# A change to a kernel

A Trainium2 kernel in raw Bass. Each change is traced through the code before it is run; then its result is given, and at the end why.

## The inputs

From the reference program:

~~~python
D_MODEL = 1024
BATCH = 1
SEQ = 128
DEPTH = 2
DEC_BATCH = 1
DEC_SEQ = 256
PAST_LEN = 128
GRID_W = 64
N_Q_HEADS = 8
N_KV_HEADS = 2
GQA_GROUP = N_Q_HEADS // N_KV_HEADS
HEAD_DIM = 64
AXIS_DIM = HEAD_DIM // 2
ATTN_WIDTH = N_Q_HEADS * HEAD_DIM
KV_WIDTH = N_KV_HEADS * HEAD_DIM
ROPE_THETA = 10000.0
Q_BLOCK = 128
HGRN_HEADS = 4
HGRN_K = 128
HGRN_V = 128
HGRN_WIDTH = HGRN_HEADS * HGRN_K
HGRN_CHUNK = 64
N_EXPERTS = 16
N_GROUPS = 4
EXPERTS_PER_GROUP = N_EXPERTS // N_GROUPS
TOP_K = 2
D_FF = 512
EPS = 1e-6
IN_WIDTHS = (ATTN_WIDTH, KV_WIDTH, KV_WIDTH, HGRN_WIDTH, HGRN_WIDTH, HGRN_WIDTH, HGRN_WIDTH, HGRN_WIDTH, D_MODEL, D_MODEL)
IN_COLS = ATTN_WIDTH + 2 * KV_WIDTH + 5 * HGRN_WIDTH + 2 * D_MODEL
kernel_name = 'hybrid_gqa_hgrn2_moe_diffusion_step'
F32 = jnp.float32
_drawn_inputs = setup_inputs
def setup_inputs(seed: int = 0) -> dict:
    key = jax.random.key(seed)
    ks = jax.random.split(key, 32)
    def nrm(k, shape, scale=1.0):
        return jax.random.normal(k, shape, F32) * scale
    return {
        'x_prompt': nrm(ks[0], (BATCH, SEQ, D_MODEL)),
        'x_sample': nrm(ks[1], (DEC_BATCH, DEC_SEQ, D_MODEL)),
        'cache_k': nrm(ks[2], (DEC_BATCH, DEPTH, N_KV_HEADS, PAST_LEN, HEAD_DIM)),
        'cache_v': nrm(ks[3], (DEC_BATCH, DEPTH, N_KV_HEADS, PAST_LEN, HEAD_DIM)),
        'state_fwd': nrm(ks[4], (DEC_BATCH, DEPTH, HGRN_HEADS, HGRN_K, HGRN_V), 0.5),
        'state_bwd': nrm(ks[5], (DEC_BATCH, DEPTH, HGRN_HEADS, HGRN_K, HGRN_V), 0.5),
        'c': nrm(ks[6], (DEC_BATCH, D_MODEL)),
        'c_ctx': nrm(ks[7], (D_MODEL,)),
        'norm1_w': 1.0 + nrm(ks[8], (DEPTH, D_MODEL), 0.02),
        'norm2_w': 1.0 + nrm(ks[9], (DEPTH, D_MODEL), 0.02),
        'w_mod': nrm(ks[10], (DEPTH, D_MODEL, 6 * D_MODEL), 0.5 * D_MODEL ** -0.5),
        'b_mod': nrm(ks[11], (DEPTH, 6 * D_MODEL), 0.02),
        'w_in': nrm(ks[12], (DEPTH, D_MODEL, IN_COLS), D_MODEL ** -0.5),
        'q_norm_w': 1.0 + nrm(ks[13], (DEPTH, HEAD_DIM), 0.02),
        'k_norm_w': 1.0 + nrm(ks[14], (DEPTH, HEAD_DIM), 0.02),
        'hgrn_lb_fwd': 1.0 + nrm(ks[15], (DEPTH, HGRN_WIDTH), 0.1),
        'hgrn_lb_bwd': 1.0 + nrm(ks[16], (DEPTH, HGRN_WIDTH), 0.1),
        'hgrn_norm_w': 1.0 + nrm(ks[17], (DEPTH, HGRN_V), 0.02),
        'w_br_attn': nrm(ks[18], (DEPTH, ATTN_WIDTH, D_MODEL), ATTN_WIDTH ** -0.5),
        'w_br_hgrn': nrm(ks[19], (DEPTH, HGRN_WIDTH, D_MODEL), HGRN_WIDTH ** -0.5),
        'w_out': nrm(ks[20], (DEPTH, D_MODEL, D_MODEL), D_MODEL ** -0.5),
        'w_router': nrm(ks[21], (D_MODEL, N_EXPERTS), D_MODEL ** -0.5),
        'b_router': nrm(ks[22], (N_EXPERTS,), 0.01),
        'w_exp_gate': nrm(ks[23], (DEPTH, N_EXPERTS, D_MODEL, D_FF), D_MODEL ** -0.5),
        'w_exp_up': nrm(ks[24], (DEPTH, N_EXPERTS, D_MODEL, D_FF), D_MODEL ** -0.5),
        'w_exp_down': nrm(ks[25], (DEPTH, N_EXPERTS, D_FF, D_MODEL), D_FF ** -0.5),
    }
def setup_inputs(seed=0):
    import zlib
    import numpy as np
    out = dict(_drawn_inputs(seed))
    spreads = {}
    factors = {'cache_k': 3.142,
     'state_fwd': 8.0,
     'state_bwd': 8.0,
     'norm1_w': 2.798,
     'q_norm_w': 8.0,
     'k_norm_w': 2.86,
     'hgrn_norm_w': 4.239}
    for name, (base, spread) in spreads.items():
        noise = np.random.default_rng([zlib.crc32(name.encode()), seed]).standard_normal(out[name].shape)
        drawn = base * np.exp(spread * noise) if base else spread * noise
        out[name] = __import__('jax').numpy.asarray(drawn.astype(out[name].dtype))
    for name, factor in factors.items():
        out[name] = (out[name] * factor).astype(out[name].dtype)
    return out
~~~

## The kernel

This version passes the check below. Parts that the changes do not touch are left out, as marked.

~~~python
from contextlib import ExitStack
import numpy as np
import concourse.bass as bass
from concourse import mybir
F32 = mybir.dt.float32
I32 = mybir.dt.int32
U8 = mybir.dt.uint8
ALU = mybir.AluOpType
ACT = mybir.ActivationFunctionType
AX = mybir.AxisListType
P = 128
D = 1024
KC = D // P
NT = 3
TOK = NT * P
DEPTH = 2
# ... lines 17 to 19 left out
NE, NG, EPG = 16, 4, 4
FF = 512
BLK = 64
# ... lines 23 to 25 left out
MAX_EXTRA = 12
YROWS = (NE + MAX_EXTRA) * BLK
XROWS = YROWS + BLK
FAR = 10000.0
NLOAD = NE - 2
XS = [len(range(s, NE, 3)) for s in (3, 4, 2)]
IDLE_TURN = 7
YS = [(NE + 1 - b) // 3 for b in range(3)]
MODS = 12
# ... lines 35 to 81 left out
def unit_slots(L):
# ... lines 83 to 85 left out
        held[s] = GROUP_NO[L, last_group(u)]
        slots.append(s)
# ... lines 88 to 94 stand in the diff
ATT_STEPS = 4 * NT
ATT_AT = {g: k for k, g in enumerate([("hq", 3)] + [("ff", h) for h in range(HH)] + [("fb", h) for h in range(HH)]
# ... lines 97 to 103 left out
Y0 = 16 * (MAX_EXTRA * BLK // P) // 3
V0 = 3
# ... lines 106 to 117 left out
    for cnd in range(2):
# ... lines 119 to 135 left out
def build(nc, a, o):
    y_prompt, y_sample, new_k, new_v, new_sf, new_sb = o
    mod_scr = nc.dram_tensor("mod_scr", [DEPTH, MODS, 2, 512], F32, kind="Internal").ap()
    part_scr = nc.dram_tensor("part_scr", [2, 4, 2, 512], F32, kind="Internal").ap()
    y_scr = nc.dram_tensor("y_scr", [YROWS, D], F32, kind="Internal").ap()
    x_scr = nc.dram_tensor("x_scr", [XROWS, D], F32, kind="Internal").ap()
    with ExitStack() as ctx:
        def sb(name, shape, dt=F32):
            return ctx.enter_context(nc.sbuf_tensor(name, shape, dt))
        def sem(name):
            return ctx.enter_context(nc.semaphore(name))
# ... lines 147 to 149 left out
        hT_gen = sb("hT_gen", [P, KC * TOK + 9240])
        modb = sb("modb", [P, 3, 2, D])
# ... lines 152 to 154 left out
        gen = hT_gen[:, KC * TOK:KC * TOK + 9240]
# ... lines 156 to 176 left out
        half = sb("half", [P, 16])
# ... lines 178 to 184 left out
        S = ring[:, 4:6, :].rearrange("p a b -> p (a b)")
        Q = S[:, 0:1536].rearrange("p (t c) -> p t c", t=NT)
        sg = Q
# ... lines 188 to 196 left out
        MB = modb[:, 0:2].rearrange("p a b c -> p (a b c)")
# ... lines 198 to 204 left out
        Cflat = [gen[:, 4608:6156], gen[:, 6156:7704]]
        Cs = [c.rearrange("p (s t) -> p s t", s=SEG) for c in Cflat]
        v_rows = gen[:, 7704:9240].rearrange("p (t c) -> p t c", t=NT)
# ... lines 208 to 212 left out
        mergedS = gen[:, 4608:4608 + KC * TOK].rearrange("p (j t) -> p j t", j=KC)
        gs = gen[:, 2560:3328].rearrange("p (b t) -> p b t", b=2)
        wo_tmp = gen[:, 3328:4352].rearrange("p (b c) -> p b c", b=2)
        weights = [ring[:, s, :] for s in range(6)] + [MB, hT_gen[:, 0:4096], rows_nw[:, :]]
        off = [4096 - KC * TOK]
        def g(n):
            off[0] += n
# ... lines 220 to 242 stand in the diff
        pG = [ctx.enter_context(nc.psum_tensor(f"pG{i}", [P, 512], F32)) for i in range(2)]
        pS = ctx.enter_context(nc.psum_tensor("pS", [P, 2, 512], F32))
# ... lines 245 to 250 stand in the diff
        cst_ready = sem("cst_ready")
# ... lines 252 to 258 left out
        mod_stored = sem("mod_stored")
# ... lines 260 to 263 left out
        mc_evac = sem("mc_evac")
        y_scaled = sem("y_scaled")
        mods_in = sem("mods_in")
        gate_in = sem("gate_in")
        sq_done = sem("sq_done")
        ms_done = sem("ms_done")
        rstd_done = sem("rstd_done")
        h_ready = sem("h_ready")
# ... lines 272 to 326 left out
        x_mid = sem("x_mid")
# ... lines 328 to 339 left out
        x_got = [sem(f"x_got{b}") for b in range(3)]
        xo_first = sem("xo_first")
        xo_got = sem("xo_got")
        e_xTp = sem("e_xTp")
        e_xT = sem("e_xT")
        e_gate = sem("e_gate")
        e_up = sem("e_up")
# ... lines 347 to 350 left out
        e_down = sem("e_down")
        e_y = sem("e_y")
        e_ydma = [sem(f"e_ydma{b}") for b in range(3)]
        v_pe = sem("v_pe")
# ... lines 355 to 369 left out
        def loads_before(L, s):
            return sum(SLOT_LOADS[l][s] + EXPERT_LOADS[s] for l in range(L))
        def landed_n(L, name):
            n = UNIT_NO[L][name]
            s = UNIT_SLOT[L][n]
# ... lines 375 to 380 stand in the diff
            "mod": lambda L, i: (mod_evac, i + 1),
# ... lines 382 to 399 left out
        def bc(ap, shape, axis):
            return ap.unsqueeze(axis).broadcast_to(shape)
        @block.sync
        def _(sp):
# ... lines 404 to 410 left out
            ov = sp.alloc_register("sp_further")
            sp.reg_mov(ov, 0)
            def unit(L, name):
                s = UNIT_SLOT[L][UNIT_NO[L][name]]
                kind, i = name
                dst = ring[:, s, :].rearrange("p (k n) -> p k n", k=KC)
                if kind == "mod":
                    c0 = 512 * (i % MODS)
                    src = a["w_mod"][i // MODS].rearrange("(k p) n -> p k n", p=P)[:, :, c0:c0 + 512]
                elif kind == "wba" or kind == "wbh":
                    dst = ring[:, s, :].rearrange("p (k n) -> p k n", k=4)
                    src = a["w_br_attn" if kind == "wba" else "w_br_hgrn"][L].rearrange("(k p) n -> p k n", p=P)
                elif kind == "wo":
                    src = a["w_out"][L].rearrange("(k p) n -> p k n", p=P)[:, :, 512 * i:512 * (i + 1)]
                else:
                    width = 256 if kind == "kv" else 512
                    c0 = COL0[name]
# ... lines 428 to 441 stand in the diff
                count_further(e)
                sp.wait_ge(v_pe, sp.snap(ov) * 4 + (V0 - 2 if gate_and_up else V0))
            for L in range(DEPTH):
                for n, name in enumerate(MIX_UNITS[L]):
                    if n >= MIX_SLOTS:
                        sp.wait_ge(group, gno(L, last_group(MIX_UNITS[L][held_before(L, n)])) + 1)
                    elif L > 0:
                        if n == 0:
                            sp.wait_ge(e_down, L * NE - 2)
                            further_done(NE - 3)
                        if n == 1:
                            sp.wait_ge(e_down, L * NE)
                            count_further(NE - 2)
                            further_done(NE - 1)
                            sp.wait_ge(yg_in[NT - 1], 32 * L)
                    unit(L, name)
                    if (L, name) == (0, ("ff", 0)):
                        sp.wait_ge(zeroed, 1)
                        for i, r in enumerate(range(NE * BLK, YROWS, P)):
                            sp.dma_start(y_scr[r:r + P, :].rearrange("p (a c) -> p a c", a=4),
                                         bc(zeros, [P, 4, 256], 1)).then_inc((*e_ydma[0:2], v_dma)[i % 3], 16)
                        sp.dma_start(y_scr[(NE - 1) * BLK:NE * BLK, :].rearrange("p (a c) -> p a c", a=4),
                                     bc(zeros[0:BLK, :], [BLK, 4, 256], 1)).then_inc(x_zero, 16)
                        for r in range(0, XROWS - BLK, P):
                            sp.dma_start(x_scr[r:r + P, :].rearrange("p (a c) -> p a c", a=4),
                                         bc(zeros, [P, 4, 256], 1)).then_inc(x_zero, 16)
                        sp.dma_start(x_scr[XROWS - BLK:XROWS, :].rearrange("p (a c) -> p a c", a=4),
                                     bc(zeros[0:BLK, :], [BLK, 4, 256], 1)).then_inc(x_zero, 16)
                for slot in FIRST_EXPERTS[L]:
                    if slot < MIX_SLOTS:
                        last = max(n for n in range(NU[L]) if UNIT_SLOT[L][n] == slot)
                        sp.wait_ge(group, gno(L, last_group(MIX_UNITS[L][last])) + 1)
                    elif slot == MIX_SLOTS:
                        sp.wait_ge(o_T, NT * (L + 1))
                        if L == 0:
# ... lines 477 to 512 stand in the diff
                sp.wait_ge(x_done, NT * (DEPTH - 1) + t + 1)
# ... lines 514 to 518 left out
        def _(pool):
# ... lines 520 to 526 left out
            def load_mod(L, v, dst, s):
                for cnd in range(2):
                    src = bc(mod_scr[L, 2 * v:2 * v + 2, cnd, :], [P, 2, 512], 0)
                    pool.dma_start(modb[:, dst, cnd, :].rearrange("p (a n) -> p a n", a=2), src).then_inc(s, 16)
            def mean_root(s, n, stat0, width, done):
                pool.wait_ge(s, n)
                return pool.tensor_tensor(stat[:, stat0:stat0 + width], stat[:, stat0:stat0 + width],
                                          half[:, 0:width], ALU.pow).then_inc(done, 1)
# ... lines 535 to 537 left out
            for L in range(DEPTH):
                for t in range(NT):
                    mean_root(ms_done, 2 * NT * L + t + 1, t, 1, rstd_done)
                if L == 0:
                    pool.wait_ge(landed[3], 16)
                    for n, (dst, name, w) in enumerate(((qnw, "q_norm_w", HD), (knw, "k_norm_w", HD), (hnw, "hgrn_norm_w", HK))):
                        for l in range(DEPTH):
                            pool.dma_start(dst[:, l, :], a[name][l:l + 1, :].broadcast_to([P, w])).then_inc(small_in, 16)
# ... lines 546 to 607 left out
                for d, dst in ((0, E[0]), (1, W[0])):
                    pool.wait_ge(lv_mm, LEV_TILES * L + NT * (LEV_STEPS - 1 + d))
                    end = Cs[d][:, :, 128:129].broadcast_to([P, SEG, P])
                    pool.tensor_tensor(dst.rearrange("p (s t) -> p s t", s=SEG), end, Cs[d][:, :, 1 - d:129 - d],
                                       ALU.subtract).then_inc(fin_D, 1)
                for t in range(NT):
                    pool.wait_ge(sg_mul, NT * L + t + 1)
                    s4 = sg[:, t, :].rearrange("p (h v) -> p h v", h=HH)
                    pool.tensor_tensor(s4, s4, bc(hnw[:, L, :], [P, HH, HK], 1), ALU.mult).then_inc(sg_ready, 1)
                for t in range(NT):
                    mean_root(o_ms, NT * L + t + 1, 64 + 4 * t, HH, o_rstd)
                pool.wait_ge(mod_stored, 16 * (L + 1))
                load_mod(L, 2, 2, gate_in)
                pool.wait_ge(group, gno(L, ("wba", KC - 1)) + 1)
                pool.wait_ge(o_mm, NT * (L + 1))
                pool.wait_ge(st_ready, 4 * (L + 1))
                load_mod(L, 3, 0, mods_in)
# ... lines 625 to 632 stand in the diff
                    for c in range(2):
# ... lines 634 to 640 stand in the diff
                                                bass.IndirectOffsetOnAxis(ap=idx[:, c, t:t + 1], axis=0)
                                                ).then_inc(yg_in[t], 16)
        @block.scalar
        def _(act):
# ... lines 645 to 655 left out
            act.wait_ge(landed[0], 16)
# ... lines 657 to 668 left out
            def parts_store(m):
# ... lines 670 to 672 left out
                act.dma_start(part_scr[b].rearrange("q c n -> (q c) n"),
                              modb[0:P:16, 2, 0, 512 * b:512 * (b + 1)]).then_inc(part_out[b], 16)
# ... lines 675 to 680 left out
            def rows_store(L):
                act.wait_ge(mod_summed, L + 1)
                act.dma_start(mod_scr[L, MOD_FIRST:MODS].rearrange("u c (j i) -> (c j) u i", i=8),
                              mrow[:, :, :]).then_inc(mod_stored, 16)
# ... lines 685 to 715 left out
            def norm1_out(L, t):
                cnd = min(t, 1)
# ... lines 718 to 724 left out
            def norm2(L):
                for t in range(NT):
                    act.wait_ge(x_mid, 2 * NT * L + 2 * t + 2)
# ... lines 728 to 755 left out
            for L in range(DEPTH):
# ... lines 757 to 810 left out
                for t in range(NT):
                    ps = sync_group(L, ("g", t))
                    act.activation(sg[:, t, :], ps, ACT.Sigmoid).then_inc(sig_done, 1)
# ... lines 814 to 836 left out
                for d in range(2):
                    dst = (new_sf, new_sb)[d][0, L].rearrange("h k v -> k h v")
                    act.dma_start(dst, St_out[:, d, :, :]).then_inc(st_stored, 16)
# ... lines 840 to 854 left out
                act.activation(sc, bank[3][:, 0:NT * NE], ACT.Sigmoid).then_inc(rt_sc, 1)
                for hf in range(2):
                    act.wait_ge(e_gather, 2 * L + hf + 1)
                    act.copy(xT01[:, :, 4 * hf:4 * hf + 4, :],
# ... lines 859 to 870 stand in the diff
                    act.wait_ge(e_y, n + 2)
                    for hf in range(2):
                        act.dma_start(y_scr[bass.ds(p * (3 * BLK) + c * BLK, BLK), 512 * hf:512 * (hf + 1)],
                                      ysb[b][BLK * hf:BLK * (hf + 1), :]).then_inc(e_ydma[b], 16)
                    if load:
                        act.wait_ge(e_xTp, p * 3 + (NLOAD * L + c))
                        for hf in range(2):
# ... lines 878 to 884 stand in the diff
                        with act.Fori(0, more):
                            b = act.snap(further)
                            act.wait_ge(v_gate, b + 1)
                            act.activation(gsil, bank[6][:, 0:256], ACT.Silu).then_inc(v_act, 1)
                            row = act.snap(further_l, min_val=0, max_val=MAX_EXTRA - 1) * BLK + NE * BLK
                            for hf in range(2):
                                act.dma_start(xrow_o[BLK * hf:BLK * (hf + 1), :],
                                              x_scr[bass.ds(row + BLK, BLK), 512 * hf:512 * (hf + 1)]).then_inc(xo_got, 16)
                            act.wait_ge(v_dve, b * 4 + 5)
                            for hf in range(2):
                                act.dma_start(y_scr[bass.ds(row, BLK), 512 * hf:512 * (hf + 1)],
# ... lines 896 to 909 stand in the diff
                act.wait_ge(e_act, n + 1)
# ... lines 911 to 913 left out
                act.wait_ge(v_dma, act.snap(further) * 32 + Y0)
                act.wait_ge(xo_got, act.snap(further) * 32 + 1)
                act.sem_inc(y_all, 1)
                act.wait_ge(e_down, n + 1)
                act.copy(ysb[0], bank[1]).then_inc(e_y, 1)
# ... lines 919 to 921 left out
        def _(dve):
# ... lines 923 to 970 left out
            def mod_cols(m):
                l, v, k0 = m // MODS, m % MODS // 2, 4 * (m % 2)
                ps = sync_group(0, ("mc", m))[:, 0:8].rearrange("p (k c) -> p k c", c=2)
                dst = modT[:, l, v, k0:k0 + 4, :]
# ... lines 975 to 980 left out
            def mod_rows(L):
                for b in range(2):
                    dve.wait_ge(part_in[b], 16 * rows_before(MOD_LEV * (L + 2), b))
                dve.wait_ge(mod_stored, 16 * L)
# ... lines 985 to 993 left out
            def norm1_out(L, t):
                cnd = min(t, 1)
                dve.wait_ge(hT_made, 2 * NT * 2 * L + 2 * t + 1)
                for k in range(4):
                    ins = dve.tensor_scalar(hT[:, k, t * P:(t + 1) * P],
                                            bank[2 + 2 * t][:, P * k:P * (k + 1)],
                                            modT[:, L, 1, k, cnd:cnd + 1], modT[:, L, 0, k, cnd:cnd + 1],
# ... lines 1001 to 1007 left out
            def gated(t):
                y0 = results[:, t, 0, :]
                link(dve.tensor_tensor(y0, y0, modb[:, 2, min(t, 1), :], ALU.mult))
            def into_x(t, y):
                return dve.tensor_tensor(xs[:, t, :], xs[:, t, :], y, ALU.add)
            def last_added(L, t, hf):
                y0 = results[:, t, 0, 512 * hf:512 * (hf + 1)]
                dve.wait_ge(last_out, NT * L + t + 1)
                link(dve.tensor_tensor(y0, bank[2 + 2 * t + hf], y0, ALU.add))
            def combine_first(L):
                dve.wait_ge(gate_in, 16 * 4 * (L + 1))
                dve.wait_ge(last_out, NT * L + 1)
                for hf in range(2):
                    ins = dve.tensor_tensor(last_y[:, 512 * hf:512 * (hf + 1)], bank[2 + hf],
                                            modb[:, 2, 0, 512 * hf:512 * (hf + 1)], ALU.mult)
                link(ins)
                link(into_x(0, last_y))
                pair(L, 0)
                gated(0)
                into_x(0, results[:, 0, 0, :]).then_inc(x_done, 1)
                pair(L, 1)
            def norm2(L, t):
# ... lines 1030 to 1034 left out
                x, scale, shift = (v.rearrange("p (c k) -> p c k", k=KC)
                                   for v in (xs[:, t, :], modb[:, 1, min(t, 1), :], modb[:, 0, min(t, 1), :]))
# ... lines 1037 to 1091 left out
            def fin(L, i, dst, src):
                dve.wait_ge(fin_E, 4 * L + i + 1)
                dve.tensor_tensor(dst, dst, src, ALU.mult).then_inc(fin_W, 1)
# ... lines 1095 to 1100 left out
            for L in range(DEPTH):
# ... lines 1102 to 1115 left out
                else:
                    combine_first(L - 1)
                    norm1_mean(L, 0)
# ... lines 1119 to 1127 stand in the diff
                        last_added(L - 1, 2, hf)
                    norm1_mean(L, 1)
                    gated(2)
# ... lines 1131 to 1181 left out
                for t in range(NT):
                    ps = sync_group(L, ("g", t))
                    dve.wait_ge(sig_done, (HH + NT) * L + HH + t + 1)
                    dve.tensor_tensor(sg[:, t, :], ps, sg[:, t, :], ALU.mult).then_inc(sg_mul, 1)
# ... lines 1186 to 1222 left out
                for t in range(NT):
# ... lines 1224 to 1226 left out
                    link(dve.tensor_tensor(o4, bank[O_BANK[t]].rearrange("p (h v) -> p h v", h=HH),
                                           bc(stat[:, 64 + 4 * t:68 + 4 * t], [P, HH, HK], 2), ALU.mult))
                    dve.tensor_tensor(orow[:, t, :], orow[:, t, :], sg[:, t, :], ALU.mult).then_inc(o_ready, 1)
                wba(L, 6)
                wba(L, 7)
                for j in range(KC):
                    ps = sync_group(L, ("wbh", j))
                    dve.wait_ge(gh_ready, KC * L + j + 1)
                    dve.tensor_tensor(gs[:, j % 2, :], ps[:, 0:TOK], gs[:, j % 2, :], ALU.mult).then_inc(wbh_done, 1)
                    dve.wait_ge(wbh_done, KC * L + j + 1)
                    dve.tensor_tensor(mergedS[:, j, :], mergedT[:, j, :], gs[:, j % 2, :], ALU.add).then_inc(merged, 1)
                norm_scale(L)
                dve.wait_ge(gate_in, 16 * (4 * L + 2))
                for n in range(2 * NT):
                    i, t = n % 2, n // 2
                    ps = sync_group(L, ("wo", n))
                    dve.tensor_tensor(wo_tmp[:, n % 2, :], ps, modb[:, 2, min(t, 1), 512 * i:512 * (i + 1)],
                                      ALU.mult).then_inc(wo_evac, 1)
                    dve.wait_ge(wo_evac, 2 * NT * L + n + 1)
                    x = xs[:, t, 512 * i:512 * (i + 1)]
                    dve.tensor_tensor(x, x, wo_tmp[:, n % 2, :], ALU.add).then_inc(x_mid, 1)
# ... lines 1248 to 1252 left out
                def xT_view(dst):
                    return dst.rearrange("p (a c) s -> p c a s", a=2)
# ... lines 1255 to 1295 left out
                dve.tensor_tensor(selm, oh0, oh1, ALU.add).then_inc(rt_sel, 1)
# ... lines 1297 to 1329 left out
                def activated(n):
                    dve.wait_ge(e_up, n + 1)
# ... lines 1332 to 1335 left out
                    dve.tensor_copy(aT_dst(aT), aT_src(5)).then_inc(e_aT, 1)
                def expert_of(p, c, turned=True):
                    activated(p * 3 + (L * NE + c))
                    if turned:
                        dve.wait_ge(e_xTp, p * 3 + (NLOAD * L + c))
                        dve.tensor_copy(xT_view(xT[(c + 1) % 3]), xT_src(4)).then_inc(e_xT, 1)
                    further_blocks(p * 3 + c, xT[c % 3])
                def further_blocks(e, x):
                    more = dve.value_load(nov[0:1, bass.ds(e, 1)], min_val=0, max_val=5)
                    with dve.If(more > 0):
                        with dve.Fori(0, more):
                            b = dve.snap(further)
                            dve.wait_ge(v_pe, b * 4 + 4)
                            dve.tensor_copy(xT_view(x), xT_src(7)).then_inc(v_dve, 1)
                            dve.wait_ge(v_pe, b * 4 + 5)
                            dve.wait_ge(v_act, b + 1)
                            dve.tensor_tensor(by_pairs(actb), pairs(bank[7][:, 0:256]), pairs(gsil),
                                              ALU.mult).then_inc(v_dve, 1)
                            dve.wait_ge(v_pe, b * 4 + 6)
                            dve.tensor_copy(aT_dst(aT_o), aT_src(6)).then_inc(v_dve, 1)
                            dve.wait_ge(v_pe, b * 4 + 7)
                            dve.wait_ge(v_dma, b * 32 + Y0)
                            dve.tensor_copy(y_o, bank[7]).then_inc(v_dve, 1)
                            dve.reg_add(further, further, 1)
                e = NE - 1
                link(dve.tensor_tensor(wlast.unsqueeze(2), t3(sc)[:, :, e:e + 1], t3(selm)[:, :, e:e + 1], ALU.mult))
                link(dve.tensor_tensor(wlast, wlast, wrec, ALU.mult))
                dve.wait_ge(e_gather, 2 * (L + 1))
                link(dve.tensor_tensor(Pm[:, :, :, :], iota.unsqueeze(1).unsqueeze(1).broadcast_to([P, NT, 2, BLK]),
                                       posm[:, :, e:e + 1].unsqueeze(3).broadcast_to([P, NT, 2, BLK]), ALU.is_equal))
                P3 = Pm.rearrange("p t e s -> p t (e s)")
                dve.tensor_tensor(P3, P3, bc(wlast, [P, NT, 2 * BLK], 2), ALU.mult).then_inc(last_onehot, 1)
# ... lines 1368 to 1378 stand in the diff
            for t in range(1, NT):
                if t > 1:
                    pair(DEPTH - 1, t)
                for hf in range(2):
                    last_added(DEPTH - 1, t, hf)
                gated(t)
                into_x(t, results[:, t, 0, :]).then_inc(x_done, 1)
        @block.tensor
        def _(pe):
            def transpose(out, in_, n=P):
                return pe.transpose(out, in_, ident[0:n, 0:n])
            def unit_in(L, name):
                s, n = landed_n(L, name)
                pe.wait_ge(landed[s], n)
# ... lines 1393 to 1516 left out
            def block64(dst_gate, dst_up, x, wg, wu):
                last = []
                for dst, w in ((dst_gate, wg), (dst_up, wu)):
                    if w is None:
# ... lines 1521 to 1527 stand in the diff
            def gather01(dst, hf):
                for k in range(4):
                    for t in range(NT):
# ... lines 1531 to 1538 stand in the diff
                return ins
            def turn(dst, src, n, c0=0):
                for c in range(c0, n):
                    ins = transpose(dst[:, P * c:P * (c + 1)], src[:, P * c:P * (c + 1)])
# ... lines 1543 to 1545 left out
            pe.sem_inc(v_pe, V0)
# ... lines 1547 to 1550 left out
            for L in range(DEPTH):
# ... lines 1552 to 1687 left out
                for t in range(NT + 1):
                    before = list(range(min(t, NT)))
                    for i, tt in enumerate(before):
                        ins = pe.matmul(bank[4][:, NE * t:NE * (t + 1)], ones, selm[:, NE * tt:NE * (tt + 1)],
                                        start=(i == 0), stop=(t == NT and i == NT - 1))
                    if t < NT:
                        ins = pe.matmul(bank[4][:, NE * t:NE * (t + 1)], tri, selm[:, NE * t:NE * (t + 1)],
# ... lines 1695 to 1700 left out
                for hf in range(2):
                    gather01(bank[4 * hf], hf).then_inc(e_gather, 1)
                pe.wait_ge(e_xT01, 2 * (L + 1))
# ... lines 1704 to 1716 stand in the diff
                        pe.wait_ge(x_got[(b + 1) % 3], p * 32 + 32 * (XS[(b + 1) % 3] * L + 1))
                        turn(bank[4], xrow[(b + 1) % 3], 2)
                    pe.wait_ge(e_act, n + 2)
                    turn(bank[5], actb, 2).then_inc(e_aTp, 1)
# ... lines 1721 to 1741 stand in the diff
                            pe.wait_ge(xo_got, done * 32 + 1)
                            pe.wait_ge(v_dve, done * 4 + 1)
                            turn(bank[7], xrow_o, 4).then_inc(v_pe, 1)
                            pe.wait_ge(v_dve, done * 4 + 2)
                            block64(bank[6], None, x, wg, None).then_inc(v_gate, 1)
                            block64(None, bank[7], x, None, wu).then_inc(v_pe, 1)
                            pe.wait_ge(v_dve, done * 4 + 3)
                            turn(bank[6], actb, 2).then_inc(v_pe, 1)
                            pe.wait_ge(v_dve, done * 4 + 4)
                            down64(bank[7], aT_o, wd).then_inc(v_pe, 1)
# ... lines 1752 to 1772 stand in the diff
                        for u in range(2):
                            ins = pe.matmul(bank[2 + 2 * t + u], lastP[64 * u:64 * u + 64, t, :],
                                            ysb[0][64 * u:64 * u + 64, :], start=True, stop=True)
                        ins.then_inc(last_out, 1)
                expert_of(0, 0, False)
                pe.wait_ge(last_onehot, L + 1)
# ... lines 1779 to 1789 stand in the diff
        "w_br_hgrn", "w_out", "w_router", "b_router", "w_exp_gate", "w_exp_up", "w_exp_down"]
# ... lines 1791 to 1811 left out
~~~

## The check

Each version is built for the chip and then run in the instruction-level simulator with its race detector on. The run must end, and the outputs must be finite and agree with the reference within bounds. A version can fail by a data race, a semaphore race, a deadlock, NaN or inf, wrong values, a read of memory that it has not written, or a refusal by the build. The simulator fills memory that was never written with NaN and refuses most reads of bytes that still belong to an earlier tile.

## Change 1, to the kernel above

~~~diff
--- before.py
+++ after.py
@@ -88,7 +88,7 @@
     return slots, held
 UNIT_SLOT = [unit_slots(L)[0] for L in range(DEPTH)]
 SLOT_LOADS = [[UNIT_SLOT[L].count(s) for s in range(9)] for L in range(DEPTH)]
-EXPERT_LOADS = [6] * 3 + [5] * 6
+EXPERT_LOADS = [6] * 2 + [5] * 7
 FIRST_EXPERTS = [[4, 5] + sorted(range(MIX_SLOTS), key=lambda s: unit_slots(L)[1][s]) for L in range(DEPTH)]
 def held_before(L, n):
     return max(i for i in range(n) if UNIT_SLOT[L][i] == UNIT_SLOT[L][n])
@@ -220,23 +220,25 @@
             assert off[0] <= 9240
             return gen[:, off[0] - n:off[0]]
         Pm = g(NT * 2 * BLK).rearrange("p (t e s) -> p t e s", t=NT, e=2)
-        lastP = g(NT * P).rearrange("p (t n) -> p t n", t=NT)
-        xrow = [g(512) for _ in range(3)]
+        lastP = Pm.rearrange("p t e s -> p t (e s)")
+        xrow = [g(512), gen[:, 7192:7704], g(512)]
         xT01 = g(2 * KC * BLK).rearrange("p (e k s) -> p e k s", e=2, k=KC)
         xT = [xT01[:, 0], xT01[:, 1], g(KC * BLK).rearrange("p (k s) -> p k s", k=KC)]
         gsil, actb = g(256), g(256)
         aT = g(256).rearrange("p (k s) -> p k s", k=4)
-        ysb = [g(512) for _ in range(3)]
+        ysb = [g(512), g(512), gen[:, 7704:8216]]
         xrow_o = g(512)
-        aT_o = g(256).rearrange("p (k s) -> p k s", k=4)
+        aT_o = aT
         y_o = g(512)
         posm = g(NT * NE).rearrange("p (t e) -> p t e", t=NT)
         rlog = y_o[:, 0:TOK]
-        sc, sel, rank, top, oh0, oh1, selm, pos, t48, idxa = [g(NT * NE) for _ in range(10)]
+        sc, sel, rank, top, oh0, oh1, selm, pos, t48, idxa = [ysb[0][:, NT * NE * i:NT * NE * (i + 1)] for i in range(10)]
         cmp1, cmp2 = gsil[:, 0:192], actb[:, 0:192]
         gsum, grank, gb = g(12), g(12), g(12)
         cnt, novf, ovs, ob = g(16), g(16), g(16), g(16)
         idxf, wsum, wrec, wlast = g(6), g(NT), g(NT), g(NT)
+        assert off[0] <= 7192
+        spare = (modb[:, 2].rearrange("p a b -> p (a b)"), gen[:, 7192:9240])
         results = S[:, 0:2 * NT * D].rearrange("p (t c d) -> p t c d", t=NT, c=2)
         last_y = xT01.rearrange("p e k s -> p (e k s)")
         zeros = S[:, 7936:8192]
@@ -245,6 +247,8 @@
         pX = [ctx.enter_context(nc.psum_tensor(f"pX{i}", [P, 512], F32)) for i in range(4)]
         bank = [pG[0][:, :], pG[1][:, :], pS[:, 0, :], pS[:, 1, :]] + [x[:, :] for x in pX]
         landed = [sem(f"landed{s}") for s in range(9)]
+        spare_in = sem("spare_in")
+        down_half = sem("down_half")
         setup_in = sem("setup_in")
         prow_silu = sem("prow_silu")
         prow_T = sem("prow_T")
@@ -375,6 +379,21 @@
             return s, 16 * (loads_before(L, s) + UNIT_SLOT[L][:n].count(s) + 1)
         def landed_e(L, s, p):
             return 16 * (loads_before(L, s) + SLOT_LOADS[L][s]) + (p + 1) * 16
+        def slots_of(e):
+            if e < 2:
+                return 3 * e, 3 * e + 1, 3 * e + 2
+            return (9, 6, 7) if e == 2 else tuple((3 * (e % 3) + i - 1) % 9 for i in range(3))
+        def nth_load(e, i):
+            return e // 3 - 1 if e > 2 and slots_of(e)[i] == 8 else e // 3
+        def rows_of(w, k):
+            return w[:, :].rearrange("p (k n) -> p k n", k=k)
+        def gate_and_up(e):
+            sg, su, _ = slots_of(e)
+            wg = [rows_of(weights[sg], KC)[:, k, :] for k in range(KC)] if sg < 9 else \
+                [rows_of(x, 4)[:, k, :] for x in spare for k in range(4)]
+            return wg, [rows_of(weights[su], KC)[:, k, :] for k in range(KC)]
+        def down_of(e):
+            return rows_of(weights[slots_of(e)[2]], 4)
         def gno(L, name):
             return GROUP_NO[L, name]
         EVAC = {
@@ -428,14 +447,18 @@
                     dst = dst[:, :, 0:width]
                     src = a["w_in"][L].rearrange("(k p) n -> p k n", p=P)[:, :, c0:c0 + width]
                 sp.dma_start(dst, src).then_inc(landed[s], 16)
-            def expert(L, e, s0, part):
+            def expert(L, e, s, part):
                 if part < 2:
                     src = a[("w_exp_gate", "w_exp_up")[part]][L, e, :, :].rearrange("(p k) n -> p (k n)", p=P)
-                    dst = weights[s0 + part]
+                    dst = weights[s]
                 else:
                     src = a["w_exp_down"][L, e, :, :].rearrange("(a p c) n -> p a (c n)", a=2, p=P)
-                    dst = weights[s0 + part].rearrange("p (a m) -> p a m", a=2)
-                return sp.dma_start(dst, src).then_inc(landed[s0 + part], 16)
+                    dst = weights[s].rearrange("p (a m) -> p a m", a=2)
+                return sp.dma_start(dst, src).then_inc(landed[s], 16)
+            def token_rows(row, dst, s):
+                for hf in range(2):
+                    sp.dma_start(dst[BLK * hf:BLK * (hf + 1), :],
+                                 x_scr[row * BLK:(row + 1) * BLK, 512 * hf:512 * (hf + 1)]).then_inc(s, 16)
             def count_further(e):
                 sp.reg_add(ov, ov, sp.value_load(nov[0:1, bass.ds(e, 1)], min_val=0, max_val=5))
             def further_done(e, gate_and_up=False):
@@ -477,36 +500,63 @@
                             for s in (*e_ydma[0:2], v_dma):
                                 sp.wait_ge(s, Y0)
                             sp.wait_ge(x_zero, X0)
-                    expert(L, slot // 3, 3 * (slot // 3), slot % 3)
+                    expert(L, slot // 3, slot, slot % 3)
+                sp.wait_ge(x_mid, 2 * NT * (L + 1))
+                for hf in range(2):
+                    sp.dma_start(spare[hf], a["w_exp_gate"][L, 2, :, :].rearrange("(p h k) n -> p h (k n)", p=P, h=2)[:, hf, :]
+                                 ).then_inc(spare_in, 16)
                 sp.wait_ge(h_ready, NT * (2 * L + 2))
-                expert(L, 2, 6, 0)
+                expert(L, 2, 6, 1)
                 sp.wait_ge(rt_log, L + 1)
-                expert(L, 2, 6, 1)
+                expert(L, 2, 7, 2)
                 sp.wait_ge(route_ready, L + 1)
                 sp.wait_ge(e_gather, 2 * (L + 1))
                 sp.wait_ge(x_put, 16 * 2 * NT * (L + 1))
                 if L > 0:
                     sp.wait_ge(y_all, L)
                     sp.wait_ge(e_xTp, NLOAD * L)
-                for row, dst, s in ((NE, xrow_o, xo_first), *((e, xrow[e % 3], x_got[e % 3]) for e in (2, 3, 4))):
-                    for hf in range(2):
-                        sp.dma_start(dst[BLK * hf:BLK * (hf + 1), :],
-                                     x_scr[row * BLK:(row + 1) * BLK, 512 * hf:512 * (hf + 1)]).then_inc(s, 16)
-                expert(L, 2, 6, 2)
-                def behind(p, c):
-                    n, e, s0 = p * 3 + c, p * 3 + (c + 3), 3 * (c % 3)
-                    sp.wait_ge(e_gate, p * 3 + (L * NE + c + 1))
-                    further_done(n, gate_and_up=True)
-                    expert(L, e, s0, 0)
-                    sp.wait_ge(e_up, p * 3 + (L * NE + c + 1))
-                    expert(L, e, s0, 1)
-                    sp.wait_ge(e_down, p * 3 + (L * NE + c + 1))
+                token_rows(NE, xrow_o, xo_first)
+                token_rows(2, xrow[2], x_got[2])
+                expert(L, 3, 8, 0)
+                token_rows(3, xrow[0], x_got[0])
+                def behind(p, c, ahead=0):
+                    n = L * NE + c + 1
+                    follow = [(c + (3 * 3 + i + ahead) // 3, (i + ahead) % 3) for i in range(3)]
+                    sp.wait_ge(e_gate, p * 3 + n)
+                    further_done(p * 3 + c, gate_and_up=True)
+                    if c == 2:
+                        token_rows(4, xrow[1], x_got[1])
+                    else:
+                        e, part = follow[0]
+                        expert(L, p * 3 + e, slots_of(e)[part], part)
+                    e, part = follow[1]
+                    sp.wait_ge(e_up, p * 3 + n)
+                    expert(L, p * 3 + e, slots_of(e)[part], part)
+                    e, part = follow[2]
+                    sp.wait_ge(e_down, p * 3 + n)
                     sp.wait_ge(v_pe, sp.snap(ov) * 4 + V0)
-                    expert(L, e, s0, 2)
-                behind(0, 0)
-                with sp.Fori(0, 4) as p:
-                    for c in range(1, 4):
+                    expert(L, p * 3 + e, slots_of(e)[part], part)
+                for c in range(3):
+                    behind(0, c, 1 if c < 2 else 0)
+                with sp.Fori(0, 3) as p:
+                    for c in range(3, 6):
                         behind(p, c)
+                sp.wait_ge(e_gate, L * NE + NE - 3)
+                further_done(NE - 4, gate_and_up=True)
+                expert(L, NE - 1, slots_of(NE - 1)[0], 0)
+                sp.wait_ge(e_up, L * NE + NE - 3)
+                expert(L, NE - 1, slots_of(NE - 1)[1], 1)
+                sp.wait_ge(e_down, L * NE + NE - 3)
+                sp.wait_ge(v_pe, sp.snap(ov) * 4 + V0)
+                s = slots_of(NE - 1)[2]
+                src = a["w_exp_down"][L, NE - 1, :, :].rearrange("(a p c) n -> p a (c n)", a=2, p=P)
+                for hf in range(2):
+                    sp.dma_start(weights[s][:, 2048 * hf:2048 * (hf + 1)], src[:, hf, :]
+                                 ).then_inc((down_half, landed[s])[hf], 16)
+                sp.wait_ge(mod_stored, 16 * (L + 1))
+                for cnd in range(2):
+                    sp.dma_start(modb[:, 2, cnd, :].rearrange("p (a n) -> p a n", a=2),
+                                 bc(mod_scr[L, 10:12, cnd, :], [P, 2, 512], 0)).then_inc(gate_in, 16)
             sp.wait_ge(x_done, NT * (DEPTH - 1) + 1)
             sp.dma_start(y_prompt[0], xs[:, 0, :]).then_inc(out_done, 16)
             for t in range(1, NT):
@@ -625,8 +675,6 @@
                 load_mod(L, 4, 1, mods_in)
                 for t in range(NT):
                     mean_root(ms_done, NT * (2 * L + 1) + t + 1, t, 1, rstd_done)
-                pool.wait_ge(x_mid, 2 * NT * (L + 1))
-                load_mod(L, 5, 2, gate_in)
                 pool.wait_ge(x_zero, X0)
                 pool.wait_ge(route_ready, L + 1)
                 for t in range(NT):
@@ -634,7 +682,7 @@
                         pool.indirect_dma_start(x_scr[:, :], bass.IndirectOffsetOnAxis(ap=idx[:, c, t:t + 1], axis=0),
                                                 hrow[:, t, :], None).then_inc(x_put, 16)
                 pool.wait_ge(y_all, L + 1)
-                pool.wait_ge(landed[1], landed_e(L, 1, NE // 3))
+                pool.wait_ge(landed[0], landed_e(L, 0, NE // 3))
                 for t in range(NT):
                     for c in range(2):
                         pool.indirect_dma_start(results[:, t, c, :], None, y_scr[:, :],
@@ -859,12 +907,14 @@
                              bank[4 * hf].rearrange("p (k e s) -> p e k s", k=4, e=2)).then_inc(e_xT01, 1)
                 act.wait_ge(route_ready, L + 1)
                 act.reg_mov(further_l, 0)
-                def expert_of(p, c, load=True):
+                def expert_of(p, c, load=True, first=False):
                     n = p * 3 + (L * NE + c)
                     b = c % 3
                     act.wait_ge(e_gate, n + 1)
                     act.wait_ge(e_act, n + 1)
                     act.activation(gsil, bank[2][:, 0:256], ACT.Silu).then_inc(e_silu, 1)
+                    if first and c == 2:
+                        further_blocks(c)
                     act.wait_ge(e_down, n + 1)
                     act.wait_ge(e_ydma[b], p * 32 + ((c // 3 + L * YS[b]) * 32 + YB[b]))
                     act.copy(ysb[b], bank[1]).then_inc(e_y, 1)
@@ -878,7 +928,8 @@
                             act.dma_start(xrow[(b + 1) % 3][BLK * hf:BLK * (hf + 1), :],
                                           x_scr[bass.ds(p * (3 * BLK) + (c + 4) * BLK, BLK),
                                                 512 * hf:512 * (hf + 1)]).then_inc(x_got[(b + 1) % 3], 16)
-                    further_blocks(p * 3 + c)
+                    if not (first and c == 2):
+                        further_blocks(p * 3 + c)
                 def further_blocks(e):
                     more = act.value_load(nov[0:1, bass.ds(e, 1)], min_val=0, max_val=5)
                     with act.If(more > 0):
@@ -896,14 +947,13 @@
                                               y_o[BLK * hf:BLK * (hf + 1), :]).then_inc(v_dma, 16)
                             act.reg_add(further, further, 1)
                             act.reg_add(further_l, further_l, 1)
-                expert_of(0, 0, False)
+                for c in range(3):
+                    expert_of(0, c, c > 0, True)
                 with act.Fori(0, 3) as p:
-                    for c in range(1, 4):
+                    for c in range(3, 6):
                         expert_of(p, c)
-                for c in range(1, 4):
-                    expert_of(3, c, c < 3)
-                for c in range(1, 3):
-                    expert_of(4, c, False)
+                for c in range(3, 6):
+                    expert_of(3, c, False)
                 further_blocks(NE - 1)
                 n = L * NE + NE - 1
                 act.wait_ge(e_gate, n + 1)
@@ -1119,9 +1169,9 @@
                     last_added(L - 1, 1, 0)
                     norm1_rows(L, 0)
                     last_added(L - 1, 1, 1)
-                    gated(1)
                     dve.wait_ge(mc_evac, MOD_FIRST * (L + 1))
                     norm1_out(L, 0)
+                    gated(1)
                     into_x(1, results[:, 1, 0, :]).then_inc(x_done, 1)
                     pair(L - 1, 2)
                     for hf in range(2):
@@ -1368,11 +1418,11 @@
                 expert_of(0, 0, False)
                 dve.wait_ge(last_turned, L + 1)
                 dve.tensor_copy(lastP, bank[0][:, 0:NT * P].rearrange("p (t n) -> p t n", t=NT)).then_inc(last_weights, 1)
+                for c in range(1, 3):
+                    expert_of(0, c)
                 with dve.Fori(0, 4) as p:
-                    for c in range(1, 4):
+                    for c in range(3, 6):
                         expert_of(p, c)
-                for c in range(1, 3):
-                    expert_of(4, c)
                 further_blocks(NE - 1, xT[1])
                 activated(L * NE + NE - 1)
             combine_first(DEPTH - 1)
@@ -1521,7 +1571,7 @@
                         continue
                     for k in range(KC):
                         for hf in range(2):
-                            ins = pe.matmul(dst[64 * hf:64 * hf + 64, 0:256], x[:, k, :], w[:, k, 256 * hf:256 * (hf + 1)],
+                            ins = pe.matmul(dst[64 * hf:64 * hf + 64, 0:256], x[:, k, :], w[k][:, 256 * hf:256 * (hf + 1)],
                                             start=(k == 0), stop=(k == KC - 1))
                     last.append(ins)
                 return last[-1]
@@ -1531,8 +1581,10 @@
                         ins = pe.matmul(dst[:, P * k:P * (k + 1)], hrow[:, t, P * (4 * hf + k):P * (4 * hf + k + 1)],
                                         Pm[:, t, :, :].rearrange("p e s -> p (e s)"), start=(t == 0), stop=(t == NT - 1))
                 return ins
-            def down64(dst, x, w):
+            def down64(dst, x, w, half=None):
                 for k in range(4):
+                    if half is not None and k in half:
+                        pe.wait_ge(*half[k])
                     for hf in range(2):
                         ins = pe.matmul(dst[64 * hf:64 * hf + 64, :], x[:, k, :], w[:, k, 512 * hf:512 * (hf + 1)],
                                         start=(k == 0), stop=(k == 3))
@@ -1704,13 +1756,15 @@
                 def expert_of(p, c, turned=True):
                     n = p * 3 + (L * NE + c)
                     b = c % 3
-                    s0, nth = 3 * b, p + c // 3
-                    wg, wu = (weights[s0 + i].rearrange("p (k n) -> p k n", k=KC) for i in range(2))
-                    wd = weights[s0 + 2].rearrange("p (k n) -> p k n", k=4)
-                    pe.wait_ge(landed[s0], landed_e(L, s0, nth))
+                    sg, su, sd = slots_of(c)
+                    wg, wu = gate_and_up(c)
+                    if sg < 9:
+                        pe.wait_ge(landed[sg], p * 16 + landed_e(L, sg, nth_load(c, 0)))
+                    else:
+                        pe.wait_ge(spare_in, 32 * (L + 1))
                     pe.wait_ge(e_silu, n + 1)
                     block64(bank[2], None, xT[b], wg, None).then_inc(e_gate, 1)
-                    pe.wait_ge(landed[s0 + 1], landed_e(L, s0 + 1, nth))
+                    pe.wait_ge(landed[su], p * 16 + landed_e(L, su, nth_load(c, 1)))
                     pe.wait_ge(e_act, n + 1)
                     block64(None, bank[3], xT[b], None, wu).then_inc(e_up, 1)
                     if turned:
@@ -1721,21 +1775,20 @@
                     if turned:
                         turn(bank[4], xrow[(b + 1) % 3], 4, 2).then_inc(e_xTp, 1)
                     pe.wait_ge(e_aT, n + 1)
-                    pe.wait_ge(landed[s0 + 2], landed_e(L, s0 + 2, nth))
+                    pe.wait_ge(landed[sd], p * 16 + landed_e(L, sd, nth_load(c, 2)))
                     pe.wait_ge(e_y, n + 1)
-                    down64(bank[1], aT, wd).then_inc(e_down, 1)
+                    down64(bank[1], aT, down_of(c)).then_inc(e_down, 1)
                     pe.wait_ge(route_ready, L + 1)
                     further_blocks(p * 3 + c, c, xT[b])
                     if turned:
                         pe.wait_ge(e_xT, p * 3 + (NLOAD * L + c))
                 def further_blocks(e, c, x, before=()):
-                    s0 = 3 * (c % 3)
-                    wg, wu = (weights[s0 + i].rearrange("p (k n) -> p k n", k=KC) for i in range(2))
-                    wd = weights[s0 + 2].rearrange("p (k n) -> p k n", k=4)
+                    wg, wu = gate_and_up(c)
+                    wd = down_of(c)
                     more = pe.value_load(nov[0:1, bass.ds(e, 1)], min_val=0, max_val=5)
                     with pe.If(more > 0):
                         for i in before:
-                                pe.wait_ge(landed[i], landed_e(L, i, NE // 3))
+                                pe.wait_ge(landed[slots_of(c)[i]], landed_e(L, slots_of(c)[i], nth_load(c, i)))
                         with pe.Fori(0, more):
                             done = pe.snap(further)
                             pe.wait_ge(xo_first, 32 * (L + 1))
@@ -1752,21 +1805,22 @@
                             pe.reg_add(further, further, 1)
                 def last_expert():
                     n = L * NE + NE - 1
-                    wg, wu = (weights[i].rearrange("p (k n) -> p k n", k=KC) for i in range(2))
-                    wd = weights[2].rearrange("p (k n) -> p k n", k=4)
-                    further_blocks(NE - 1, 0, xT[1], range(3))
-                    pe.wait_ge(landed[0], landed_e(L, 0, NE // 3))
+                    e = NE - 1
+                    sg, su, sd = slots_of(e)
+                    wg, wu = gate_and_up(e)
+                    further_blocks(e, e, xT[1], range(3))
+                    pe.wait_ge(landed[sg], landed_e(L, sg, nth_load(e, 0)))
                     pe.wait_ge(e_silu, n + 1)
                     block64(bank[2], None, xT[0], wg, None).then_inc(e_gate, 1)
-                    pe.wait_ge(landed[1], landed_e(L, 1, NE // 3))
+                    pe.wait_ge(landed[su], landed_e(L, su, nth_load(e, 1)))
                     pe.wait_ge(e_act, n + 1)
                     block64(None, bank[3], xT[0], None, wu).then_inc(e_up, 1)
                     pe.wait_ge(e_act, n + 2)
                     turn(bank[5], actb, 2).then_inc(e_aTp, 1)
                     pe.wait_ge(e_aT, n + 1)
-                    pe.wait_ge(landed[2], landed_e(L, 2, NE // 3))
                     pe.wait_ge(e_y, n + 1)
-                    down64(bank[1], aT, wd).then_inc(e_down, 1)
+                    down64(bank[1], aT, down_of(e), {0: (down_half, 16 * (L + 1)),
+                                                     2: (landed[sd], landed_e(L, sd, nth_load(e, 2)))}).then_inc(e_down, 1)
                     pe.wait_ge(last_weights, L + 1)
                     pe.wait_ge(e_y, n + 2)
                     for t in range(NT):
@@ -1779,11 +1833,11 @@
                 for t in range(NT):
                     ins = transpose(bank[0][:, P * t:P * (t + 1)], Pm[:, t, :, :].rearrange("p e s -> p (e s)"))
                 ins.then_inc(last_turned, 1)
+                for c in range(1, 3):
+                    expert_of(0, c)
                 with pe.Fori(0, 4) as p:
-                    for c in range(1, 4):
+                    for c in range(3, 6):
                         expert_of(p, c)
-                for c in range(1, 3):
-                    expert_of(4, c)
                 last_expert()
 _INS = ["x_prompt", "x_sample", "cache_k", "cache_v", "state_fwd", "state_bwd", "c", "c_ctx", "norm1_w", "norm2_w",
         "w_mod", "b_mod", "w_in", "q_norm_w", "k_norm_w", "hgrn_lb_fwd", "hgrn_lb_bwd", "hgrn_norm_w", "w_br_attn",
~~~

### Trace

1. The hunks in order.
- `EXPERT_LOADS` is re-counted per slot.
- `lastP` aliases `Pm`, `aT_o` aliases `aT`, and the routing tiles move into `ysb[0]`. `xrow[1]` and `ysb[2]` move into `gen[:, 7192:8216]`, and `spare` is added over `modb[:, 2]` and `gen[:, 7192:9240]`.
- Semaphores `spare_in` and `down_half` are added, with helpers `slots_of`, `nth_load`, `gate_and_up` and `down_of`.
- SP gets a new load schedule, `token_rows`, a split last down load and the `gate_in` reload taken from Pool.
- Pool waits on `landed[0]`.
- ACT, DVE and PE peel experts 0 to 2 and run their loops over `c` = 3..5 in place of 1..3. ACT moves the further blocks of expert 2.
- DVE moves `gated(1)` after `norm1_out(L, 0)`.
- `block64` indexes a list, `down64` gains `half`, and PE waits use the new slot helpers.

2. Slot counts. `slots_of` gives 0: (0,1,2), 1: (3,4,5), 2: (9,6,7), 3: (8,0,1), 4: (2,3,4), 5: (5,6,7), then period 3 up to 15: (8,0,1). Slots 0 and 1 load for 0,3,...,15, six times. Slot 2 loads for 0,4,7,10,13, five times; slot 5 for 1,5,8,11,14; slot 8 for 3,6,9,12,15. This equals `[6] * 2 + [5] * 7`. `nth_load` gives 0 for expert 3 in slot 8 and 1 for expert 4 in slot 2, and `p * 16` adds one load per trip. The weight waits are exact.

3. Space. `off` starts at 4096 - 3072 = 1024. Adding Pm 384, two xrow 1024, xT01 1024, xT 512, gsil/actb 512, aT 256, two ysb 1024, xrow_o 512, y_o 512, posm 48, 36, 64 and 15 gives 6947, below 7192. Ten tiles of 48 columns are 480, inside `ysb[0]`. Neither assertion fires.

4. Are the routing tiles in `ysb[0]` dead before ACT writes it? DVE reads `sc` and `selm` for `wlast` before `expert_of(0, 0, False)`. ACT copies into `ysb[0]` only behind `e_down` of expert 0, which needs `e_aT` from that later DVE code. No clobber there.

5. Is `spare` free when loaded? SP waits `x_mid` at `2 * NT * (L + 1)`, so the `modb[:, 2]` products and the `wo` matmuls reading `mergedS` (gen 4608 to 7680) are over. Other users of gen 7192 to 9240 are partly left out. PE waits `spare_in` at `32 * (L + 1)`, the sum of two DMAs of 16.

6. SP order. `behind(0, 0, 1)` gives follow (3,1), (3,2), (4,0), hence slots 0, 1, 2 after the gate, up and down of expert 0. `behind(0, 1, 1)` gives (4,1), (4,2), (5,0), slots 3, 4, 5. `behind(0, 2)` loads token row 4 into `xrow[1]`, then slots 6 and 7. The loop covers experts 3 to 11 and the tail handles expert 12, loading 15. `ov` still counts experts 0 to 12. Each reuse follows its reader.

7. Expert 2's gate half lies under `xrow[1]` and `ysb[2]`. SP writes `xrow[1]` after `e_gate` and `further_done(2, gate_and_up=True)`. ACT writes `ysb[2]` after `further_blocks(c)`, whose `v_gate` waits cover the last gate read. PE's further blocks do not need `e_y` of expert 2, so no cycle forms: PE asks for it only before expert 3's `down64`.

8. ACT counts. The `e_ydma` wait carries `c // 3`, so `c` = 4 and `p` = 0 counts the right earlier store. The token rows use `c + 4`: expert 1 loads row 5 into `xrow[2]`, expert 2 row 6 into `xrow[0]`, expert 3 row 7 into `xrow[1]`, and expert 11 row 15.

9. PE's token-row wait. The line stands outside every hunk, so it is unchanged: `pe.wait_ge(x_got[(b + 1) % 3], p * 32 + 32 * (XS[(b + 1) % 3] * L + 1))`. Does it still count right once `c` runs 3..5? It has no `c // 3`. In layer 0:
- expert 1 (p=0, c=1): `x_got[2] >= 32`, row 2, first load. Right.
- expert 2 (c=2): `x_got[0] >= 32`, row 3, first load. Right.
- expert 3 (p=0, c=3): `x_got[1] >= 32`, row 4, first load. Right.
- expert 4 (p=0, c=4): `x_got[2] >= 32`, but the turn must read row 5, the second load of `xrow[2]`, complete at 64.
- expert 5 (p=0, c=5): `x_got[0] >= 32`, but row 6 is complete at 64.
- middle, expert 10 (p=2, c=4): waits 96; row 11 is the fourth load, at 128.
- last, expert 14 (p=3, c=5): waits 128; row 15 is the fifth load, at 160.
The old loop reached expert 4 as p=1, c=1 and so waited 64. The re-based loop leaves two of three waits one load short.

10. Does another edge order the read for expert 4? The writer is ACT's `act.dma_start(xrow[(b + 1) % 3]...)` issued in expert 1 behind `e_xTp`, incrementing only `x_got[2]`. Later ACT increments such as `e_silu` and `e_y` show that the DMA was issued, not that it landed. The Trainium skill, on DMA, states that only the full completion count of the semaphore shows that data has landed. No other printed wait takes `x_got[2]` to 64 before `turn(bank[4], xrow[(b + 1) % 3], 2)` in expert 4. The value 32 was already met in expert 1. DMA write and PE read of `xrow[2]` are unordered.

11. Remaining places. `aT_o = aT`: PE matmuls complete in program order, as the skill's TensorE page has it, and DVE's writes follow PE increments after the previous `down64`. `lastP` over `Pm` is written after `last_turned`, when the transposes have read it. `gate_in` still gets two DMAs of 16, now from SP. In the split down load, half 0 covers k = 0,1 and half 1 covers k = 2,3, matching waits at 0 and 2. No new operand looks illegal: the spare destination and source are both [128, 2048].

12. Weighing. Nothing printed points to a build refusal or a deadlock before layer 0's experts. The short `x_got` wait holds on every schedule from expert 4 on, because the completion increment never reaches PE. In practice the rows probably land in time, so wrong values are less likely than a report by the race detector. The forecast is a data race on `xrow[2]` between ACT's row DMA and PE's transpose.

Verdict before the run: it fails with a data race (chance of passing: 4 in 100).

### Result

The version failed with a data race.

~~~text
RaceCondition: Single-core race (core 0)
READ(hT_gen) without proper synchronization with prior op WRITE(hT_gen) that updates x_got2 to 48, but this READ only waited on x_got2 >= 32. The prior op is SDMA packets on HWDGE queue of Activation (qActDynamicHW) engines 0,1,2,3,4,5,6,7,8,9,10,11,12,13,14,15 (#27 on engine 0).
Prior Instruction I-1680 : ACT DMACopy wait:S[e_xTp]>=1 out=[dt.float32@hT_gen_set+4992:[[12312, 64], [1, 512]]] in=[dt.float32@x_scr_set+327680:[[1024, 64], [1, 512]]] queue=qActDynamicHW mode=Copy oob_is_err=True cce_op=AluOpType.bypass single_packet=False ant_dge_precooked=False  update:S[x_got2]+=16
Current Instruction I-8050 :  PE Matmult wait:S[x_got2]>=R[PE_tmp_7889] out=[dt.float32@pX0_set:[[512, 128], [1, 128]]] in=[dt.float32@const_set:[[784, 128], [1, 128]], dt.float32@hT_gen_set+4992:[[12312, 128], [1, 128]]] start_tensor_calc=True stop_tensor_calc=True is_transpose=True tile_size=(128, 128) tile_position=(0, 0) 
~~~

## Trying a fix

Steps 9 and 10 found it: x_scr offset 327680 is row 5, whose first half raises x_got2 to 48; PE waits for 32. The re-based c needs (c - 1) // 3 more loads. Expert 15's further blocks likewise omit down_half for the split down weights.

~~~diff
--- before.py
+++ after.py
@@ -1769,5 +1769,5 @@
                     block64(None, bank[3], xT[b], None, wu).then_inc(e_up, 1)
                     if turned:
-                        pe.wait_ge(x_got[(b + 1) % 3], p * 32 + 32 * (XS[(b + 1) % 3] * L + 1))
+                        pe.wait_ge(x_got[(b + 1) % 3], p * 32 + 32 * (XS[(b + 1) % 3] * L + (c - 1) // 3 + 1))
                         turn(bank[4], xrow[(b + 1) % 3], 2)
                     pe.wait_ge(e_act, n + 2)
@@ -1790,4 +1790,6 @@
                         for i in before:
                                 pe.wait_ge(landed[slots_of(c)[i]], landed_e(L, slots_of(c)[i], nth_load(c, i)))
+                        if before:
+                            pe.wait_ge(down_half, 16 * (L + 1))
                         with pe.Fori(0, more):
                             done = pe.snap(further)
~~~

Experts 1 to 3 still wait for one load, while experts 4 and 5 wait for two and each trip adds one; using c // 3 would make expert 3 wait for row 7, which cannot be loaded yet. The down_half increment is issued before the landed increment already awaited, so no cycle is added. The main risk is a later race, in reused gen or modb columns, that the first stop hid. Chance of passing: 77 in 100.

The patched version stopped with an error in the simulator.

~~~text
RuntimeError: Attempt to update semaphore #132 gate_in but it's being used by a software dma
~~~

### A second try, on top of the first

The first fault is gone: no race is reported, and an error that it hid now shows. The message names gate_in and a software DMA, but not the refused instruction. Pool's `load_mod(L, 2, 2, gate_in)` raises gate_in by software DMA; the change put the second reload on SP, whose DMAs are HWDGE, with the same semaphore. Before the change Pool issued both. SP's reload therefore needs a semaphore without Pool DMAs. `spare_in`, raised by SP alone, serves and adds none. Per layer it then rises by 32 for the gate halves and by 32 for the reload: PE waits for 32 * (2 * L + 1), `combine_first` for 64 * (L + 1). Pool leaves gate_in 32 per layer, so the wait before the `wo` products becomes 32 * (L + 1).

~~~diff
--- before.py
+++ after.py
@@ -557,5 +557,5 @@
                 for cnd in range(2):
                     sp.dma_start(modb[:, 2, cnd, :].rearrange("p (a n) -> p a n", a=2),
-                                 bc(mod_scr[L, 10:12, cnd, :], [P, 2, 512], 0)).then_inc(gate_in, 16)
+                                 bc(mod_scr[L, 10:12, cnd, :], [P, 2, 512], 0)).then_inc(spare_in, 16)
             sp.wait_ge(x_done, NT * (DEPTH - 1) + 1)
             sp.dma_start(y_prompt[0], xs[:, 0, :]).then_inc(out_done, 16)
@@ -1066,5 +1066,5 @@
                 link(dve.tensor_tensor(y0, bank[2 + 2 * t + hf], y0, ALU.add))
             def combine_first(L):
-                dve.wait_ge(gate_in, 16 * 4 * (L + 1))
+                dve.wait_ge(spare_in, 64 * (L + 1))
                 dve.wait_ge(last_out, NT * L + 1)
                 for hf in range(2):
@@ -1287,5 +1287,5 @@
                     dve.tensor_tensor(mergedS[:, j, :], mergedT[:, j, :], gs[:, j % 2, :], ALU.add).then_inc(merged, 1)
                 norm_scale(L)
-                dve.wait_ge(gate_in, 16 * (4 * L + 2))
+                dve.wait_ge(gate_in, 32 * (L + 1))
                 for n in range(2 * NT):
                     i, t = n % 2, n // 2
@@ -1762,5 +1762,5 @@
                         pe.wait_ge(landed[sg], p * 16 + landed_e(L, sg, nth_load(c, 0)))
                     else:
-                        pe.wait_ge(spare_in, 32 * (L + 1))
+                        pe.wait_ge(spare_in, 32 * (2 * L + 1))
                     pe.wait_ge(e_silu, n + 1)
                     block64(bank[2], None, xT[b], wg, None).then_inc(e_gate, 1)
~~~

Only Pool now raises gate_in and only SP raises spare_in. The reload follows e_gate of expert 12, hence PE's wait; the next layer's halves follow x_mid, hence the DVE wait, so the counts do not mix. A left-out wait on gate_in would hang, and layer 1 may still hide a race in the aliased columns; the printed order makes both unlikely. Chance of passing: 77 in 100.

The patched version passed the check.

The patched version passed in the simulator and was not run on a chip. The patch cures both faults: the wait covers the right load, and Pool and SP raise separate semaphores. It keeps the schedule; `spare_in` now counts two kinds of load. The added `down_half` wait was not tested alone. "A left-out wait on gate_in would hang" holds only where its count exceeds Pool's 32 per layer.

## Why change 1 failed

The deciding rule comes from the Trainium skill's DMA page: data has landed only at the full completion count. Before the change each trip began at `c` = 1, so the first load and `p` gave the count exactly. With `c` over 3..5, `p` no longer steps between experts 3 and 4, and the expression needs a term in `c`.

A chip has no other printed order here, so PE could turn stale rows whenever the DMA is late.

The second fault rests on the simulator's own message: it refused an update of a semaphore that a software DMA was using. A DMA issued from Pool is SWDGE, one issued from SP is HWDGE. The second run shows the refusal in the simulator; it does not show what a chip would do with such sharing.

The trace in hindsight. The forecast was right. Step 9 decided it, and step 10 named the ACT DMA that the message names.

Step 12 has one false clause: "the completion increment never reaches PE". PE does wait for 64 on `x_got[2]`, at expert 7 (`p` = 1, `c` = 4: 32 + 32), three experts late.

Step 11 says "`gate_in` still gets two DMAs of 16". That holds for the reload alone: in the failing version `gate_in` got four per layer, two from Pool's `load_mod(L, 2, 2, gate_in)` and two from SP. The step saw the move to SP but not that the two issuers then shared a semaphore, which the simulator refused once the race was gone.

Step 11 also matched the split down load only against the last `down64`. The further blocks of expert 15 read both halves and waited only on `landed`.

Step 5 rested partly on left-out lines; the pass of the patched version shows no fault there in the simulator.

To carry over. When a change re-bases a loop index that semaphore thresholds are computed from, recompute every wait in the body for the new first trips, including waits outside the diff, and compare each with the number of the load it must cover. When a DMA moves to another issuing engine, also check which other DMAs raise its semaphore.
